# A change to a kernel

A Trainium2 kernel in Tile. Each change is traced through the code before it is run; then its result is given, and at the end why.

## The inputs

From the reference program:

~~~python
D_MODEL = 1024
BATCH = 1
SEQ = 256
DEPTH = 1
CHUNK = 64
Q_BLOCK = 128
N_MEM = 256
MIX_WIDTH = D_MODEL
FOX_WIDTH = MIX_WIDTH // 2
HGRN_WIDTH = MIX_WIDTH - FOX_WIDTH
FOX_HEAD_DIM = 64
FOX_HEADS = FOX_WIDTH // FOX_HEAD_DIM
HGRN_KEY_DIM = 128
HGRN_HEADS = HGRN_WIDTH // HGRN_KEY_DIM
HGRN_VAL_DIM = HGRN_WIDTH // HGRN_HEADS
X_HEADS = 4
X_HEAD_DIM = D_MODEL // X_HEADS
D_FF = 4 * D_MODEL
EPS = 1e-6
SPLITS = (FOX_WIDTH, FOX_WIDTH, FOX_WIDTH, FOX_HEADS, HGRN_WIDTH, HGRN_WIDTH, HGRN_WIDTH, HGRN_WIDTH)
IN_COLS = sum(SPLITS)
MEM_TOKENS = 256
N_MEM_HEADS = 4
DH_MEM = 128
MEM_WIDTH = N_MEM_HEADS * DH_MEM
N_DIFF_HEADS = 8
DH_DIFF = 64
DIFF_Q_WIDTH = N_DIFF_HEADS * 2 * DH_DIFF
DIFF_V_WIDTH = N_DIFF_HEADS * 2 * DH_DIFF
POOL_WINDOWS = (2, 4, 8, 16)
POOL_GROUPS = len(POOL_WINDOWS)
POOL_GROUP_WIDTH = 128
POOL_WIDTH = POOL_GROUPS * POOL_GROUP_WIDTH
N_BRANCHES = 3
D_FF_2 = 2816
CONV_WIDTH = 3
NORM_EPS = 1e-6
_drawn_inputs = setup_inputs
def setup_inputs(seed=0):
    out = dict(first_inputs(seed))
    for name, value in second_inputs(seed + 1).items():
        if name != "x":
            out[name + "_2"] = value
    return out
def setup_inputs(seed=0):
    import zlib
    import numpy as np
    out = dict(_drawn_inputs(seed))
    spreads = {}
    factors = {'norm_mix_g': 2.892,
     'hgrn_lb_logits': 8.0,
     'hgrn_norm_g': 5.323,
     'norm_x_g': 8.0,
     'norm_mem_g': 8.0,
     'lambda_q1_2': 64.0,
     'lambda_k1_2': 3.225,
     'lambda_q2_2': 22.04,
     'norm_mem_2': 8.0,
     'conv_b_2': 3.411,
     'norm_ff_g': 8.0,
     'lambda_k2_2': 8.0,
     'subln_g_2': 8.0,
     'pool_scale_2': 8.0}
    for name, (base, spread) in spreads.items():
        noise = np.random.default_rng([zlib.crc32(name.encode()), seed]).standard_normal(out[name].shape)
        drawn = base * np.exp(spread * noise) if base else spread * noise
        out[name] = __import__('jax').numpy.asarray(drawn.astype(out[name].dtype))
    for name, factor in factors.items():
        out[name] = (out[name] * factor).astype(out[name].dtype)
    return out
~~~

## The kernel

This version passes the check below. Parts that the changes do not touch are left out, as marked.

~~~python
from contextlib import ExitStack
import numpy as np
import concourse.bass as bass
import concourse.tile as tile
from concourse import mybir
from concourse.masks import make_identity
from concourse._compat import with_exitstack
F32 = mybir.dt.float32
F32R = mybir.dt.float32r
BF16 = mybir.dt.bfloat16
U8 = mybir.dt.uint8
AF = mybir.ActivationFunctionType
ALU = mybir.AluOpType
AX = mybir.AxisListType
P = 128
T = 256
D = 1024
EPS = 1e-6
NEG = -1e30
LEVELS = (1, 2, 4, 8, 16, 32)
N_RAW = 3
N_SPLIT = 6
HALVES = (slice(0, 512), slice(512, D))
TILES = (slice(0, P), slice(P, 3 * P))
class Granule:
    def __init__(self, src, nk, ncol, by_col):
        self.src, self.nk, self.ncol, self.by_col = src, nk, ncol, by_col
        self.raw, self.parts = None, [None, None]
@with_exitstack
def two_blocks(ctx: ExitStack, tc: tile.TileContext, a: dict, out: bass.AP):
    nc = tc.nc
    ctx.enter_context(tc.manual_schedule(engines={mybir.EngineType.PE}))
    const = ctx.enter_context(tc.tile_pool(name="const", bufs=1))
    wraw = ctx.enter_context(tc.tile_pool(name="wraw", bufs=N_RAW))
    wspl = ctx.enter_context(tc.tile_pool(name="wspl", bufs=N_SPLIT))
    gpool = ctx.enter_context(tc.tile_pool(name="gpool", bufs=2))
    ppool = ctx.enter_context(tc.tile_pool(name="ppool", bufs=2))
    small = ctx.enter_context(tc.tile_pool(name="small", bufs=16))
    dram = ctx.enter_context(tc.tile_pool(name="dram", bufs=1, space=bass.MemoryType.DRAM))
    psum = ctx.enter_context(tc.tile_pool(name="psum", bufs=2, space=bass.MemoryType.PSUM))
    V, S, G, PE = nc.vector, nc.scalar, nc.gpsimd, nc.tensor
    uid = [0]
    def nm(base):
        uid[0] += 1
        return f"{base}_{uid[0]}"
    h = const.tile([P, 2, D], F32, name="h")
    xh = const.tile([P, 8, T], F32, name="xh")
    xl = const.tile([P, 8, T], F32, name="xl")
    mh = const.tile([P, 8, T], F32, name="mh")
    ml = const.tile([P, 8, T], F32, name="ml")
    eh = const.tile([P, 8, T], F32, name="eh")
    el = const.tile([P, 8, T], F32, name="el")
    R = [const.tile([P, 2048], F32, name=f"r{i}") for i in range(6)]
    XT, MT, ME = (xh, xl), (mh, ml), (eh, el)
    def mm_t():
        return psum.tile([P, 512], F32, tag="mm", name=nm("mm"))
    def tp_t():
        return psum.tile([P, 512], F32, tag="tp", name=nm("tp"))
    def s_t():
        return psum.tile([P, 512], F32, tag="s", name=nm("s"), bufs=4)
    def sm_t():
        return small.tile([P, 8], F32, tag="sm", name=nm("sm"))
    def p_t():
        return ppool.tile([P, 768], F32, tag="P", name=nm("P"))
    def pt_t():
        return ppool.tile([P, 768], F32, tag="PT", name=nm("PT"))
    def r32(ap):
        return ap.bitcast(F32R)
    def gain(name):
        g = gpool.tile([P, D], F32, tag="g", name=nm("g"))
        ap = a[name]
        row = ap if len(ap.shape) == 2 else ap.rearrange("(o d) -> o d", o=1)
        nc.sync.dma_start(g, row.to_broadcast([P, D]))
        return g
    stream = []
    prog = []
    later = []
    at_dma, at_split, n_used = [0], [0], [0]
    def feed():
        while at_dma[0] < len(stream) and at_split[0] >= 2 * (at_dma[0] - N_RAW + 1):
            g = stream[at_dma[0]]
            g.raw = wraw.tile([P, g.nk, g.ncol], F32, tag="w", name=nm("w"))
            src = g.src.rearrange("(k p) c -> p k c", p=P)
            nc.sync.dma_start(g.raw, src)
            at_dma[0] += 1
    def split_next(pieces=None, low=V):
        g, i = stream[at_split[0] // 2], at_split[0] % 2
        if g.by_col:
            c = g.ncol // 2
            src, shape = g.raw[:, :, i * c:(i + 1) * c], [P, g.nk, c]
        else:
            k = g.nk // 2
            src, shape = g.raw[:, i * k:(i + 1) * k, :], [P, k, g.ncol]
        hi = wspl.tile(shape, F32R, tag="wh", name=nm("wh"))
        lo = wspl.tile(shape, F32R, tag="wl", name=nm("wl"))
        g.parts[i] = (hi, lo)
        at_split[0] += 1
        if pieces is None:
            S.copy(hi, src)
            low.tensor_tensor(lo, src, hi.bitcast(F32), op=ALU.subtract)
        else:
            k = shape[1] // 2
            for p in (np.s_[:, 0:k, :], np.s_[:, k:, :]):
                def piece(p=p):
                    S.copy(hi[p], src[p])
                    V.tensor_tensor(lo[p], src[p], hi[p].bitcast(F32), op=ALU.subtract)
                pieces.append(piece)
        feed()
    def pump(lead=N_SPLIT - 1):
        if at_split[0] < 2 * len(stream) and at_split[0] < n_used[0] + lead:
            split_next()
    def part(g, i, low=V):
        while g.parts[i] is None:
            assert at_split[0] < n_used[0] + N_SPLIT
            split_next(low=low)
        return g.parts[i]
    def release():
        n_used[0] += 1
    def place(fn, gran=None, pieces=()):
        if gran is not None:
            stream.append(gran)
        prog.append((fn, list(pieces)))
    def run(units, at=None):
        at = at or {}
        for i, (fn, gran) in enumerate(units):
            place(fn, gran, at.get(i, ()))
    def do(*pieces):
        prog.append((None, list(pieces)))
    def emit():
        for fn, pieces in prog:
            evac = fn() if fn is not None else None
            todo = later[:]
            later.clear()
            for f in todo:
                f()
            if fn is not None:
                pump()
            if evac is not None:
                evac()
            for f in pieces:
                f()
    def then(*fns):
        def go():
            fns[0]()
            if fns[1:]:
                then(*fns[1:])
        later.append(go)
    def mm3(o, lh, ll, rh, rl, first, last, rl_last=False):
        PE.matmul(o, lh, rh, start=first, stop=False)
        if rl_last:
            PE.matmul(o, ll, rh, start=False, stop=False)
        PE.matmul(o, lh, rl, start=False, stop=last and rl_last)
        if not rl_last:
            PE.matmul(o, ll, rh, start=False, stop=last)
    def a_units(src, xt, evac, nk=8):
        g = Granule(src, nk, 2048 // nk, True)
        st = {}
        def block(o, b, w, c):
            for k in range(nk):
                mm3(o[:, b * T:(b + 1) * T], w[0][:, k, c], w[1][:, k, c],
                    r32(xt[0][:, k, :]), r32(xt[1][:, k, :]), k == 0, k == nk - 1)
        def unit(i):
            w = part(g, i)
            if nk == 8:
                if i == 0:
                    st["o"] = mm_t()
                block(st["o"], i, w, slice(0, P))
                release()
                return (lambda: evac(0, st["o"])) if i else None
            else:
                o = mm_t()
                for b in range(2):
                    block(o, b, w, slice(b * P, (b + 1) * P))
                release()
                return lambda: evac(i, o)
        return [(lambda: unit(0), g), (lambda: unit(1), None)]
    def b_part(w, xt, t, k0, o, first, last):
        tok = slice(t * P, (t + 1) * P)
        for k in range(2):
            mm3(o, r32(xt[0][:, k0 + k, tok]), r32(xt[1][:, k0 + k, tok]), w[0][:, k, :], w[1][:, k, :],
                first and k == 0, last and k == 1)
    def b_units(src, xt, evac):
        gs_ = [Granule(src[kq * 512:(kq + 1) * 512, :], 4, 512, False) for kq in range(2)]
        st = {}
        def unit(i):
            if i == 0:
                st["o"] = [mm_t(), mm_t()]
            w = part(gs_[i // 2], i % 2)
            for t in range(2):
                b_part(w, xt, t, 2 * i, st["o"][t], i == 0, i == 3)
            release()
            def ev():
                for t in range(2):
                    evac(t, st["o"][t])
            return ev if i == 3 else None
        return [(lambda i=i: unit(i), gs_[i // 2] if i % 2 == 0 else None) for i in range(4)]
    def cols(w, c0, g):
        return w[:, c0 + g * 256:c0 + (g + 1) * 256]
    def ev_to(dst, scale=None):
        def ev(i, o):
            if scale is None:
                V.tensor_copy(dst, o)
            else:
                S.mul(dst, o, scale)
        return ev
    def grid(w, c0, n, dst, scale=None, xt=XT):
        u = []
        for g in range(n):
            u += a_units(cols(w, c0, g), xt, ev_to(dst[:, g * 512:(g + 1) * 512], scale))
        return u
    def rows(w, c0, n, dst, xt=XT):
        u = []
        for i in range(n):
            u += b_units(w[:, c0 + i * 512:c0 + (i + 1) * 512], xt,
                         lambda t, o, i=i: (V.tensor_copy if t else S.copy)(dst[:, t, i * 512:(i + 1) * 512], o))
        return u
    half = const.tile([P, 1], F32, name="half")
    one = const.tile([P, 1], F32, name="one")
    def power(v, n):
        r = sm_t()
        G.tensor_tensor(r[:, :n], v[:, :n], half.to_broadcast([P, n]), op=ALU.pow)
        return r
    def square(src, acc, eng=S):
        junk = small.tile([P, 512], BF16, tag="junk", name=nm("junk"), bufs=2)
        if eng is S:
            S.activation(junk, src, AF.Square, scale=1.0 / 32, accum_out=acc)
        else:
            V.scalar_tensor_tensor(junk, src, 1.0 / 1024, src, op0=ALU.mult, op1=ALU.mult, accum_out=acc)
    def rstd_row(ss):
        v = sm_t()
        V.tensor_scalar(v[:, 0:1], ss[:, 0:1], ss[:, 1:2], EPS, op0=ALU.add, op1=ALU.add)
        return power(v, 1)
    def scale_row(dst, src, r, g):
        for n in range(2):
            V.scalar_tensor_tensor(dst[:, HALVES[n]], src[:, HALVES[n]], r[:, 0:1], g[:, HALVES[n]],
                                   op0=ALU.mult, op1=ALU.mult)
    def xn_half(t):
        return R[4][:, t * D:(t + 1) * D]
    def split_to(dst, sl, src, scale=None):
        hi, lo = dst
        if scale is None:
            S.copy(r32(hi[sl]), src)
            V.tensor_tensor(r32(lo[sl]), src, hi[sl], op=ALU.subtract)
        else:
            S.activation(r32(hi[sl]), src, AF.Copy, scale=scale)
            V.scalar_tensor_tensor(r32(lo[sl]), src, scale, hi[sl], op0=ALU.mult, op1=ALU.subtract)
    def turn_rows(xn, t, dst, tile=tp_t):
        for c in range(2):
            o = tile()
            for k in range(4):
                kk = 4 * c + k
                PE.transpose(o[:, k * P:(k + 1) * P], xn[:, kk * P:(kk + 1) * P], ident)
            split_to(dst, np.s_[:, 4 * c:4 * c + 4, t * P:(t + 1) * P],
                     o.rearrange("p (k t) -> p k t", k=4))
    def turn_causal(pm):
        o = tp_t()[:, 0:384]
        for i in range(3):
            PE.transpose(o[:, i * P:(i + 1) * P], pm[:, i * P:(i + 1) * P], ident)
        return o
# ... lines 260 to 279 left out
        def norm():
            V.reciprocal(rs[:, 0:2], sums[:, 0:2])
            for t in range(2):
                V.tensor_scalar(pm[:, t, :], pm[:, t, :], rs[:, t:t + 1], None, op0=ALU.mult)
        then(norm)
        return pm
    def turn_full(pm):
        o = tp_t()
        for m in range(2):
            for t in range(2):
                PE.transpose(o[:, m * T + t * P:m * T + (t + 1) * P], pm[:, t, m * P:(m + 1) * P], ident)
        pt = pt_t()[:, 0:512]
        S.copy(pt, o)
        return pt.rearrange("p (m t) -> p m t", m=2)
    class Heads:
        def __init__(self, score, turn, pv):
            self.f, self.p, self.t = (score, turn, pv), {}, {}
        def S(self, i):
            def go():
                self.p[i] = self.f[0](i)
            return go
        def T(self, i):
            def go():
                self.t[i] = self.f[1](self.p.pop(i))
            return go
        def V(self, i):
            def go():
                self.f[2](i, self.t.pop(i))
            return go
    class Tail:
        def __init__(self, t, o, g):
            self.t, self.o, self.g, self.ss = t, o, g, sm_t()
            self.h, self.x = h[:, t, :], xn_half(t)
        def half(self, n):
            hn = self.h[:, HALVES[n]]
            V.tensor_tensor(hn, self.o[n], hn, op=ALU.add)
            self.sum_times(hn, n)
        def sum_times(self, src, n):
            square(src, self.ss[:, n:n + 1])
            if n:
                self.r = rstd_row(self.ss)
            self.times(src, n, 0)
        def times(self, src, n, i):
            V.tensor_tensor(self.x[:, HALVES[n]], src, self.g[i][:, HALVES[n]], op=ALU.mult)
        def scale(self, dst, r):
            for n in range(2):
                V.tensor_scalar(dst[:, HALVES[n]], self.x[:, HALVES[n]], r[:, 0:1], None, op0=ALU.mult)
        def renorm(self):
            ss = sm_t()
            for n in range(2):
                square(self.h[:, HALVES[n]], ss[:, n:n + 1])
            r = rstd_row(ss)
            for n in range(2):
                self.times(self.h[:, HALVES[n]], n, 1)
            self.scale(self.x, r)
        def finish(self):
            self.scale(self.x, self.r)
        def turn(self):
            turn_rows(self.x, self.t, XT)
    class BlockEnd(Tail):
        def finish(self):
            self.scale(self.h, self.r)
            self.renorm()
    class PostNorm(Tail):
        def half(self, n):
            self.sum_times(self.o[n], n)
        def scale(self, dst, r):
            V.tensor_scalar(dst[:, HALVES[0]], self.x[:, HALVES[0]], r[:, 0:1], None, op0=ALU.mult)
            S.mul(dst[:, HALVES[1]], self.x[:, HALVES[1]], r[:, 0:1])
        def add(self, c):
            V.scalar_tensor_tensor(self.h[:, c], self.x[:, c], self.r[:, 0:1], self.h[:, c],
                                   op0=ALU.mult, op1=ALU.add)
        def finish(self):
            for n in range(2):
                self.add(HALVES[n])
            self.renorm()
# ... lines 356 to 366 left out
    def end_stage(tails, close, fill, lead=None):
        def first():
            for _ in range(2):
                pump(N_SPLIT)
            close(0)()
            tails()[0].finish()
        def second():
            close(1)()
            tails()[1].finish()
# ... lines 376 to 382 left out
    def out_stage(src, xt, tail, gains, fill=(), at=None, lead=None):
        at = at or {}
        held = (2, 3) if lead is not None else ()
# ... lines 386 to 404 left out
        def close(t):
            def go():
                for n, j in ([(0, j) for j in held] if t else []) + [(1, j) for j in range(4)]:
                    if held and (t, n, j) == (1, 1, 3):
                        st["tails"][0].turn()
                    b_part(part(gr[n, j // 2], j % 2), xt, t, 2 * j, st["o"][t][n], j == 0, j == 3)
                    if t == 1:
                        release()
                    if t == 1 and n == 0 and j == 3:
                        st["tails"][t].half(0)
                st["tails"][t].half(1)
            return go
        end_stage(lambda: st["tails"], close, fill, lead)
    def ffn(ng, up, w_down, tail, gains, fill=(), hold=2, ahead=2):
        st = {}
        ups = [up(i) for i in range(ng)]
        gr = [Granule(w_down[i * 256:(i + 1) * 256, :], 2, D, False) for i in range(ng)]
        def start():
            st["o"] = [[s_t(), s_t()] for _ in range(2)]
            st["g"] = gains()
            st["tails"] = [tail(t, st["o"][t], st["g"]) for t in range(2)]
        def down(i, k, t, n):
            w, y = part(gr[i], k), ups[i][1]
            tok = slice(t * P, (t + 1) * P)
            mm3(st["o"][t][n], r32(y[0][:, k, tok]), r32(y[1][:, k, tok]),
                w[0][:, 0, HALVES[n]], w[1][:, 0, HALVES[n]], i == 0 and k == 0, i == ng - 1 and k == 1)
        def unit(i, k):
            for t in range(2):
                for n in range(2):
                    down(i, k, t, n)
            release()
        for i in range(-ahead, ng):
            if i == 0:
                do(start)
            if i + ahead < ng:
                run(ups[i + ahead][0])
            if i < 0:
                continue
            if i < ng - hold:
                for k in range(2):
                    place(lambda i=i, k=k: unit(i, k), gr[i] if k == 0 else None)
            else:
                stream.append(gr[i])
        def close(t):
            def go():
                for n in range(2):
                    for i in range(ng - hold, ng):
                        for k in range(2):
                            down(i, k, t, n)
                            if t == 1 and n == 1:
                                release()
                    st["tails"][t].half(n)
            return go
        end_stage(lambda: st["tails"], close, fill)
    ident = const.tile([P, P], F32, name="ident")
    causal = const.tile([P, T], BF16, name="causal")
    dist = const.tile([P, T], F32, name="dist")
    lvl = const.tile([P, 512], U8, name="lvl")
    vt = const.tile([P, 190], F32, name="vt")
    lamv = const.tile([P, 4, 64], F32, name="lamv")
    lam = const.tile([P, 4], F32, name="lam")
    lbc = const.tile([P, 8], F32, name="lbc")
    fbias = const.tile([8, 1], F32, name="fbias")
    cnt = const.tile([P, 4, 16], F32, name="cnt")
    pw = const.tile([P, 4, P], F32, name="pw")
    negF = dram.tile([8, T], F32, name="negF")
    nlam = lam[:, 2:3]
    pool_scale = vt[:, 8:12]
    conv_b = vt[:, 12:56]
    conv_w = (vt[:, 102:146], vt[:, 146:190], vt[:, 56:100])
    hgrn_g = vt[:, 100:101]
    subln_g = vt[:, 101:102]
    w_in = a["w_in"][0]
    rt = const.tile([P, 2], F32, name="rt")
    rB = R[3][:, 1792:2048]
    rB2 = rB.unsqueeze(1).to_broadcast([P, 2, T])
    def start():
        xin = a["x"][0].rearrange("(t p) d -> p t d", p=P)
        grow = R[5][0:8, 0:P]
        nc.scalar.dma_start(grow, a["norm_mix_g"][0].rearrange("(k p) -> k p", p=P))
        w0 = stream[0]
        w0.raw = wraw.tile([P, w0.nk, w0.ncol], F32, tag="w", name=nm("w"))
        src = w0.src.rearrange("(k p) c -> p k c", p=P)
        nc.sync.dma_start(h[:, 0, :], xin[:, 0, :])
        for k in range(2):
            nc.sync.dma_start(w0.raw[:, k, :], src[:, k, :])
        nc.sync.dma_start(h[:, 1, :], xin[:, 1, :])
        nc.sync.dma_start(w0.raw[:, 2:4, :], src[:, 2:4, :])
        at_dma[0] = 1
        feed()
        V.memset(half, -0.5)
        V.memset(one, 1.0)
        make_identity(nc, ident)
        g = const.tile([P, 8], F32, name="g8")
        o = mm_t()[:, 0:P]
        for _ in range(8):
            PE.matmul(o, ident, ident, start=True, stop=True)
        go = mm_t()[:, 0:8]
        PE.transpose(go, grow, ident[0:8, 0:8])
        V.tensor_copy(g, go)
        pieces = []
        for _ in range(2):
            split_next(pieces)
        def turn(t):
            o = [s_t(), s_t()]
            for k in range(8):
                PE.transpose(o[k // 4][:, k % 4 * P:(k % 4 + 1) * P], h[:, t, k * P:(k + 1) * P], ident)
            for k in range(8):
                split_to(XT, np.s_[:, k, t * P:(t + 1) * P], o[k // 4][:, k % 4 * P:(k % 4 + 1) * P], g[:, k:k + 1])
                if k % 2 and len(pieces) > 2 * (1 - t):
                    pieces.pop(0)()
        for t in range(2):
            turn(t)
            fv_part(0, t)
        release()
        ss = [sm_t(), sm_t()]
        for t in range(2):
            for n in range(2):
                square(h[:, t, HALVES[n]], ss[t][:, n:n + 1], (S, V)[n])
            V.tensor_copy(rt[:, t:t + 1], rstd_row(ss[t])[:, 0:1])
        st1 = ppool.tile([P, 768], F32, tag="P", name="st1")
        st2 = ppool.tile([P, 768], F32, tag="P", name="st2")
        nc.sync.dma_start(st1[0:8, :P], a["hgrn_lb_logits"].rearrange("l (c p) -> (l c) p", p=P))
        nc.sync.dma_start(st1[8:12, :P], a["pool_scale_2"][0].rearrange("(c p) -> c p", p=P))
        nc.sync.dma_start(st1[12:56, :P], a["conv_b_2"][0].rearrange("(c p) -> c p", p=P))
        nc.sync.dma_start(st1[56:100, :P], a["conv_w_2"][0, 2].rearrange("(c p) -> c p", p=P))
        nc.sync.dma_start(st1[100:101, :P], a["hgrn_norm_g"])
        nc.sync.dma_start(st1[101:102, :P], a["subln_g_2"])
        nc.sync.dma_start(st2[0:88, :P], a["conv_w_2"][0, 0:2].rearrange("l (c p) -> (l c) p", p=P))
        lvlf = ppool.tile([P, 768], F32, tag="PT", name="lvlf")
        def vectors():
            pv = tp_t()
            PE.transpose(pv[:, 0:102], st1[0:102, :P], ident[0:102, 0:102])
            PE.transpose(pv[:, 102:190], st2[0:88, :P], ident[0:88, 0:88])
            V.tensor_copy(vt, pv[:, 0:190])
            lb, oml, lbt, lbm = sm_t(), sm_t(), sm_t(), sm_t()
            V.tensor_tensor(lbm[:, 0:4], vt[:, 0:4], vt[:, 4:8], op=ALU.max)
            V.tensor_tensor(lbt[:, 0:4], vt[:, 0:4], lbm[:, 0:4], op=ALU.subtract)
            V.tensor_tensor(lbt[:, 4:8], vt[:, 4:8], lbm[:, 0:4], op=ALU.subtract)
            S.activation(lb, lbt, AF.Exp)
            V.tensor_tensor(oml[:, 0:4], lb[:, 0:4], lb[:, 4:8], op=ALU.add)
# ... lines 546 to 548 left out
        def tables():
            V.tensor_copy(lvl, lvlf[:, 0:512])
            V.tensor_scalar(causal, dist, -1000.0, NEG, op0=ALU.is_lt, op1=ALU.mult)
            G.memset(attn, 0.0)
        def row_factors():
            ones, diag = R[4][:, 0:P], R[4][:, P:3 * P]
            G.memset(ones, 1.0)
            for t in range(2):
                V.tensor_scalar(diag[:, t * P:(t + 1) * P], ident, rt[:, t:t + 1], None, op0=ALU.mult)
            o = s_t()[:, 0:T]
            PE.matmul(o, ones, diag, start=True, stop=True)
            V.tensor_copy(rB, o)
        def load_tables():
            nc.sync.dma_start(lvlf[:, 0:512], a["c_lvl"])
            nc.sync.dma_start(fbias, a["fox_f_bias"].rearrange("o h -> h o"))
            nc.sync.dma_start(dist, a["c_dist"])
        def load_later():
            for i, n in enumerate(("lambda_q1_2", "lambda_q2_2", "lambda_k1_2", "lambda_k2_2")):
                nc.sync.dma_start(lamv[:, i, :], a[n].to_broadcast([P, 64]))
            nc.sync.dma_start(cnt, a["c_cnt"])
            nc.sync.dma_start(pw, a["pool_w_2"][0].rearrange("g c d -> c g d"))
        def difference():
            V.tensor_tensor(lamv[:, 0:2, :], lamv[:, 0:2, :], lamv[:, 2:4, :], op=ALU.mult)
            V.tensor_reduce(lam[:, 0:2], lamv[:, 0:2, :], axis=AX.X, op=ALU.add)
            S.activation(lam[:, 0:2], lam[:, 0:2], AF.Exp)
            V.tensor_tensor(nlam, lam[:, 1:2], lam[:, 0:1], op=ALU.subtract)
            V.tensor_scalar(nlam, nlam, -0.2, None, op0=ALU.add)
        start.vectors, start.tables, start.difference = vectors, tables, difference
        start.load_tables, start.load_later, start.row_factors = load_tables, load_later, row_factors
    def start_in_order():
        with tc.manual_schedule():
            start()
    stream.append(Granule(w_in[0:512, 1024:1544], 4, 520, False))
    do(start_in_order)
    f_, q_ = R[0][:, 0:1024], R[0][:, 1024:2048]
    k_, gs = R[1][:, 0:1024], R[1][:, 1024:2048]
    fq = R[2][:, 0:1024].rearrange("p (j t) -> p j t", j=4)
    fk = R[2][:, 1024:2048].rearrange("p (j t) -> p j t", j=4)
    fv = R[3][:, 0:1024].rearrange("p (t c) -> p t c", t=2)
    gi = R[3][:, 1024:2048].rearrange("p (t c) -> p t c", t=2)
    attn = R[4][:, 0:1024]
    def ev_gf(g):
        def ev(i, o):
            s = slice(g * 512, (g + 1) * 512)
            V.tensor_tensor(f_[:, s].rearrange("p (b t) -> p b t", b=2), o.rearrange("p (b t) -> p b t", b=2), rB2,
                            op=ALU.mult)
            S.activation(f_[:, s], f_[:, s], AF.Sigmoid)
            def rest():
                for b in range(2):
                    j = 2 * g + b
                    sj = slice(j * T, (j + 1) * T)
                    V.tensor_scalar(f_[:, sj], f_[:, sj], lbc[:, 4 + j:5 + j], lbc[:, j:j + 1],
                                    op0=ALU.mult, op1=ALU.add)
                G.tensor_scalar(k_[:, s], f_[:, s], -1.0, 1.0, op0=ALU.mult, op1=ALU.add)
            then(rest)
        return ev
    def ev_token(dst, scale=None, silu=False):
        def ev(i, o):
            d, o = (x.rearrange("p (b t) -> p b t", b=2) for x in (dst, o))
            if scale is None:
                V.tensor_tensor(d, o, rB2, op=ALU.mult)
            else:
                V.scalar_tensor_tensor(d, o, scale, rB2, op0=ALU.mult, op1=ALU.mult)
            if silu:
                S.activation(dst, dst, AF.Silu)
        return ev
# ... lines 615 to 621 left out
    def chunks():
        return [(c * 4 + j, slice(j * T + c * P, j * T + (c + 1) * P)) for c in range(2) for j in range(4)]
    def later_blocks(b):
        s = s_t()
        for i, x in chunks():
            q2 = q_[:, x].rearrange("p (n two h) -> p n two h", two=2, h=b)[:, :, 1, :]
            o = s[:, i * 64:(i + 1) * 64].rearrange("p (n h) -> p n h", h=b)
            if b == 64:
                PE.matmul(o[0:64, 0, :], k_[:, x.start:x.start + 64], q2[:, 0, :], start=True, stop=True)
            else:
                PE.matmul(o, k_[:, x], q2, start=True, stop=True)
        return s
    def decay(b):
        n = 512 // b
        f = "p (n two h) -> p n two h"
        tv = Tl[b].rearrange("p (n two) -> p n two", two=2)
        qr = q_.rearrange(f, two=2, h=b)[:, :, 1, :]
        kl = k_.rearrange(f, two=2, h=b)[:, :, 0, :]
        V.tensor_tensor(qr, qr, tv[:, :, 0:1].to_broadcast([P, n, b]), op=ALU.mult)
        V.tensor_tensor(kl, kl, tv[:, :, 1:2].to_broadcast([P, n, b]), op=ALU.mult)
        if b < 64:
            V.tensor_tensor(Tl[2 * b].unsqueeze(2), tv[:, :, 0:1], tv[:, :, 1:2], op=ALU.mult)
    def at_c(c):
        return attn[:, c * 512:(c + 1) * 512]
    def lev_diag():
        s = [s_t(), s_t()]
        for i, x in chunks():
            PE.matmul(s[i // 4][:, i % 4 * P:(i % 4 + 1) * P], k_[:, x], q_[:, x], start=True, stop=True)
        V.tensor_tensor(q_, q_, f_, op=ALU.mult)
        f = "p (g t) -> p g t"
        for c in range(2):
            V.copy_predicated(at_c(c).rearrange(f, g=4), lvl[:, 384:512].unsqueeze(1).to_broadcast([P, 4, P]),
                              s[c].rearrange(f, g=4))
# ... lines 655 to 666 left out
    def lev64():
        s = later_blocks(64)
        decay(64)
        V.tensor_copy(attn.rearrange("p (g t) -> p g t", g=8)[0:64, :, 64:P],
                      s[0:64, :].rearrange("p (g t) -> p g t", g=8))
    def lev128():
        s = s_t()
        for j in range(4):
            PE.matmul(s[:, j * P:(j + 1) * P], k_[:, j * T:j * T + P], q_[:, j * T + P:(j + 1) * T],
                      start=True, stop=True)
        S.copy(offd, s)
    levels = [lev_diag] + [lambda i=i: lev(i) for i in range(6)] + [lev64, lev128]
    def h_out(c):
        def go():
            o = s_t()
            for j in range(4):
                oj = o[:, j * P:(j + 1) * P]
                js = slice(j * P, (j + 1) * P)
                if c == 1:
                    PE.matmul(oj, offd[:, js], gi[:, 0, js], start=True, stop=False)
                PE.matmul(oj, at_c(c)[:, js], gi[:, c, js], start=(c == 0), stop=True)
            ss, v = sm_t(), sm_t()
            sq = pt_t()[:, 0:512]
            S.activation(sq, o, AF.Square)
            f = "p (j v) -> p j v"
            st = {}
            def sums():
                V.tensor_reduce(ss[:, 0:4], sq.rearrange(f, j=4), axis=AX.X, op=ALU.add)
                V.tensor_scalar(v[:, 0:4], ss[:, 0:4], 1.0 / P, EPS, op0=ALU.mult, op1=ALU.add)
                st["r"] = power(v, 4)
            def scale():
                V.tensor_tensor(at_c(c).rearrange(f, j=4), o.rearrange(f, j=4),
                                st["r"][:, 0:4].unsqueeze(2).to_broadcast([P, 4, P]), op=ALU.mult)
                G.tensor_tensor(at_c(c), at_c(c), gs[:, c * 512:(c + 1) * 512], op=ALU.mult)
            then(sums, scale)
        return go
    def h_turn(c):
        def go():
            o = tp_t()
            for j in range(4):
                PE.transpose(o[:, j * P:(j + 1) * P], at_c(c)[:, j * P:(j + 1) * P], ident)
            split_to(MT, np.s_[:, 4:8, c * P:(c + 1) * P], o.rearrange("p (k t) -> p k t", k=4), hgrn_g)
        return go
    ff = []
    fv_g = [stream[0], Granule(w_in[512:D, 1024:1544], 4, 520, False)]
    fv_o = []
    def fv_part(i, t):
        if len(fv_o) == t:
            fv_o.append((mm_t(), tp_t()))
        w = part(fv_g[i // 2], i % 2)
        tok = slice(t * P, (t + 1) * P)
        for k in range(2):
            for c in range(2):
                cs = slice(c * 260, (c + 1) * 260)
                mm3(fv_o[t][c][:, 0:260], r32(xh[:, 2 * i + k, tok]), r32(xl[:, 2 * i + k, tok]),
                    w[0][:, k, cs], w[1][:, k, cs], i == 0 and k == 0, i == 3 and k == 1, True)
    def fv_unit(i):
        for t in range(2):
            fv_part(i, t)
        release()
        def ev():
            for t in range(2):
                o, r = fv_o[t], rt[:, t:t + 1]
                ff.append(sm_t())
                for dst, src in ((fv[:, t, 0:260], o[0][:, 0:260]), (ff[t], o[1][:, 252:260]),
                                 (fv[:, t, 260:512], o[1][:, 0:252])):
                    if t:
                        V.tensor_scalar(dst, src, r, None, op0=ALU.mult)
                    else:
                        S.mul(dst, src, r)
        return ev if i == 3 else None
    fox_bias = [x.rearrange("p (e c) -> p e c", e=2) for x in
                (R[3][:, 1024:1792], R[0][:, 512:1280], R[0][:, 1280:2048], R[1][:, 0:768])]
    def forget():
        o = s_t()[0:8, 0:T]
        for t in range(2):
            PE.transpose(o[:, t * P:(t + 1) * P], ff[t], ident)
        z = p_t()[0:8, :].rearrange("p (i t) -> p i t", i=3)
        V.tensor_scalar(z[:, 0, :], o, fbias, None, op0=ALU.add)
# ... lines 746 to 750 left out
        def cum():
            V.tensor_tensor(z[:, 0, :], z[:, 1, :], z[:, 0, :], op=ALU.subtract)
            V.memset(z[:, 1, :], 0.0)
            V.tensor_tensor_scan(z[:, 2, :], z[:, 0, :], z[:, 1, :], 0.0, op0=ALU.add, op1=ALU.add)
        then(cum, lambda: nc.sync.dma_start(negF, z[:, 2, :]))
    def load_bias(*pairs):
        def go():
            for p in pairs:
                row = negF[2 * p:2 * p + 2, :].rearrange("(o e) t -> o e t", o=1)
                nc.sync.dma_start(fox_bias[p][:, :, 0:P], row[:, :, 0:P].to_broadcast([P, 2, P]))
                nc.sync.dma_start(fox_bias[p][:, :, P:3 * P], row.to_broadcast([P, 2, T]))
            def mask():
                for p in pairs:
                    for e in range(2):
                        b = fox_bias[p][:, e, :].rearrange("p (n s) -> p n s", n=3)[:, 0:3:2, :]
                        G.tensor_tensor(b, b, causal[:, P:T].unsqueeze(1).to_broadcast([P, 2, P]), op=ALU.add)
            then(lambda: None, mask)
        return go
    def fox_scores(p):
        s = [s_t(), s_t()]
        for t in range(2):
            tile = TILES[t]
# ... lines 773 to 777 left out
        def norm():
            rs = sm_t()
            V.reciprocal(rs[:, 0:4], sums[:, 0:4])
            for e in range(2):
                for i in range(2):
                    eng = V if i else G
                    eng.tensor_scalar(pm[:, e, TILES[i]], pm[:, e, TILES[i]], rs[:, 2 * e + i:2 * e + i + 1], 1.0,
                                      op0=ALU.mult, op1=ALU.mult)
        then(norm)
        return pm
    def fox_turn(pm):
        pt = pt_t().rearrange("p (e c) -> p e c", e=2)
        for e in range(2):
            o = turn_causal(pm[:, e, :])
            if e:
                V.tensor_copy(pt[:, e, :], o)
            else:
                S.copy(pt[:, e, :], o)
        return pt
    def fox_pv(p, pt):
        o = tp_t()[:, 0:T]
        for e in range(2):
            hd = 2 * p + e
            oe = o[64 * e:64 * e + 64, :]
            vs = slice(hd * 64, hd * 64 + 64)
            PE.matmul(oe[:, 0:P], fv[:, 0, vs], pt[:, e, 0:P], start=True, stop=True)
            PE.matmul(oe[:, P:T], fv[:, 0, vs], pt[:, e, P:T], start=True, stop=False)
            PE.matmul(oe[:, P:T], fv[:, 1, vs], pt[:, e, T:3 * P], start=False, stop=True)
        split_to(MT, np.s_[:, p, :], o)
# ... lines 807 to 809 left out
        def load():
            src = a[name][0].rearrange("(t p) d -> p t d", p=P)
            st["g"] = gain(gname)
            for t in range(2):
                nc.sync.dma_start(xs[t], src[:, t, :])
        def sums(t):
            def go():
                ss = sm_t()
                for n in range(2):
                    square(xs[t][:, HALVES[n]], ss[:, n:n + 1])
                def mean():
                    st["r"] = rstd_row(ss)
                then(mean, lambda: scale_row(xs[t], xs[t], st["r"], st["g"]))
            return go
# ... lines 824 to 842 left out
    at = {
        2: [lambda: start.load_tables()], 3: [lambda: start.row_factors()], 4: [lambda: start.vectors()], 5: [forget],
        8: [load_bias(0)], 7: [lambda: start.tables()], 11: [lambda: start.load_later()],
        13: [levels[0], m_load], 14: [levels[1]], 15: [levels[2], lambda: start.difference()], 16: [levels[3], m_s0],
        17: [levels[4]], 18: [levels[5], m_s1], 19: [levels[6]], 20: [levels[7]], 21: [levels[8], fox.S(0)],
        22: [load_bias(1, 2, 3)], 23: [fox.T(0)], 24: [fox.S(1)], 25: [fox.V(0), m_t0],
# ... lines 849 to 855 left out
    def x_scores(hd):
        s = s_t().rearrange("p (t m) -> p t m", t=2)
        for t in range(2):
            for c in range(2):
                j = 2 * hd + c
                PE.matmul(s[:, t, :], xq[:, j, t * P:(t + 1) * P], xkT[:, j, :], start=(c == 0), stop=(c == 1))
        return full_softmax(s)
    def x_pv(hd, pt):
        o = tp_t()
        for c in range(2):
            cs = slice(hd * 256 + c * P, hd * 256 + (c + 1) * P)
            for m in range(2):
                PE.matmul(o[:, c * T:(c + 1) * T], xv[:, m, cs], pt[:, m, :], start=(m == 0), stop=(m == 1))
        split_to(MT, np.s_[:, 2 * hd:2 * hd + 2, :], o.rearrange("p (c t) -> p c t", c=2))
# ... lines 870 to 882 left out
    def y_tiles(i):
        f = "p (q k t) -> p q k t"
        v = R[i % 4][:, 0:1024].rearrange(f, q=2, k=2)
        y = MT[i // 2 % 2].rearrange("p k t -> p (k t)")[:, i % 2 * 1024:(i % 2 + 1) * 1024].rearrange(f, q=2, k=2)
        return v[:, 0], v[:, 1], y[:, 0], y[:, 1]
    w1 = a["w1"][0]
    def up1(i):
        ra, tt, yh, yl = y_tiles(i)
        def ev(_, o):
            S.activation(ra, o.rearrange("p (k t) -> p k t", k=2), AF.Relu)
            S.activation(r32(yh), ra, AF.Square)
            G.tensor_tensor(tt, ra, ra, op=ALU.mult)
            then(lambda: V.tensor_tensor(r32(yl), tt, yh, op=ALU.subtract))
        return a_units(cols(w1, 0, i), XT, ev), (yh, yl)
    ffn(16, up1, a["w2"][0], BlockEnd, lambda: [gain("final_norm_g"), gain("norm_mix_pre_2")], fill_mv)
    w2i = a["w_in_2"][0]
    QM, UP, GT = 3584, 3072, 4096
# ... lines 900 to 907 left out
    def gates(br):
        u_ = []
        for g in range(4):
            dst = gate[:, g * 512:(g + 1) * 512]
            def ev(i, o, dst=dst):
                S.activation(dst, o, AF.Sigmoid)
            u_ += a_units(cols(w2i, GT + br * D, g), XT, ev)
        return u_
    def m_scores(hd):
        s = s_t().rearrange("p (t m) -> p t m", t=2)
        for t in range(2):
            PE.matmul(s[:, t, :], qm[:, hd, t * P:(t + 1) * P], mk[:, hd, :], start=True, stop=True)
        return full_softmax(s)
    def m_pv(hd, pt):
        o = tp_t()[:, 0:T]
        for m in range(2):
            PE.matmul(o, mv[:, m, hd * P:(hd + 1) * P], pt[:, m, :], start=(m == 0), stop=(m == 1))
        split_to((oh, ol), np.s_[:, hd, :], o)
    def pool_window(g):
        def go():
            w = 2 << g
            tmp = [R[4][:, 1024:1280], R[4][:, 1280:1536]]
            src = u[:, g, :]
            n, i = 1, 0
            while n < w:
                dst = pl[:, g, :] if 2 * n == w else tmp[i % 2]
                G.tensor_copy(dst[:, 0:n], src[:, 0:n])
                G.tensor_tensor(dst[:, n:T], src[:, n:T], src[:, 0:T - n], op=ALU.add)
                src = dst
                i += 1
                n *= 2
            d = pl[:, g, :]
            G.tensor_tensor(d[:, 0:16], d[:, 0:16], cnt[:, g, :], op=ALU.mult)
            then(lambda: None, lambda: V.scalar_tensor_tensor(d, d, 1.0 / w, u[:, g, :],
                                                              op0=ALU.mult, op1=ALU.subtract))
        return go
    def pool_mix(g):
        def go():
            o = tp_t()[:, 0:T]
            PE.matmul(o, pw[:, g, :], pl[:, g, :], start=True, stop=True)
            split_to((ph, pl_), np.s_[:, g, :], o, pool_scale[:, g:g + 1])
        return go
    def ev_branch(c0, first, final=False):
        def ev(i, o):
            s = slice(c0 + i * 512, c0 + (i + 1) * 512)
            if first:
                V.tensor_tensor(mix[:, s], o, gate[:, s], op=ALU.mult)
                return
            V.tensor_tensor(gate[:, s], o, gate[:, s], op=ALU.mult)
            G.tensor_tensor(mix[:, s], mix[:, s], gate[:, s], op=ALU.add)
            if final:
                j = s.start // T
                then(lambda: split_to(XT, np.s_[:, j:j + 2, :], mix[:, s].rearrange("p (k t) -> p k t", k=2)))
        return ev
    def branch(w, xt, first):
        u_ = []
        for c in range(2):
            u_ += a_units(w[:, c * 512:(c + 1) * 512], xt, ev_branch(c * D, first), nk=4)
        return u_
# ... lines 967 to 978 left out
    def d_scores(hd):
        bias = small.tile([P, T], BF16, tag="bias", name=nm("bias"), bufs=2)
# ... lines 981 to 1001 left out
    def d_turn_p(pm):
        o = turn_causal(pm[:, 0, :])
        pt = pt_t()[:, 0:384]
        S.copy(pt, o)
        return pt
    def d_pv(hd, pt):
        o = tp_t()[:, 0:T]
        hs = slice(hd * P, (hd + 1) * P)
        PE.matmul(o[:, 0:P], pt[:, 0:P], vd[:, 0, hs], start=True, stop=True)
        PE.matmul(o[:, P:T], pt[:, P:T], vd[:, 0, hs], start=True, stop=False)
        PE.matmul(o[:, P:T], pt[:, T:3 * P], vd[:, 1, hs], start=False, stop=True)
        V.tensor_copy(ao[:, :, hs], o.rearrange("p (t v) -> p t v", t=2))
    def d_norm(q4):
        def go():
            hs = slice(q4 * 512, (q4 + 1) * 512)
            ss, v = sm_t(), sm_t()
            f = "p (j v) -> p j v"
            sq = [qd[:, q4 * D + t * 512:q4 * D + (t + 1) * 512] for t in range(2)]
            for t in range(2):
                S.activation(sq[t], ao[:, t, hs], AF.Square)
            st = {}
            def sums():
                for t in range(2):
                    V.tensor_reduce(ss[:, 4 * t:4 * t + 4], sq[t].rearrange(f, j=4), axis=AX.X, op=ALU.add)
                V.tensor_scalar(v, ss, 1.0 / P, EPS, op0=ALU.mult, op1=ALU.add)
                st["r"] = power(v, 8)
            def scale():
                r = st["r"]
                V.tensor_scalar(r, r, 0.8, None, op0=ALU.mult)
                for t in range(2):
                    av = ao[:, t, hs].rearrange(f, j=4)
                    V.tensor_tensor(av, av, r[:, 4 * t:4 * t + 4].unsqueeze(2).to_broadcast([P, 4, P]), op=ALU.mult)
            then(sums, scale)
        return go
    def d_turn(q4, t):
        def go():
            o = tp_t()
            for j in range(4):
                c = q4 * 512 + j * P
                PE.transpose(o[:, j * P:(j + 1) * P], ao[:, t, c:c + P], ident)
            split_to(MT, np.s_[:, 4 * q4:4 * q4 + 4, t * P:(t + 1) * P], o.rearrange("p (k t) -> p k t", k=4),
                     subln_g)
        return go
# ... lines 1045 to 1066 left out
    g_psum = [[None, None], [None, None]]
    def lead(t, turn):
        def unit():
            for c in range(2):
                g_psum[c][t] = s_t() if c else mm_t()
                n = 2 if c else 4
                for i in range(n):
                    if t == 0 and (c, i) == (1, 1):
                        turn()
                    b_part(part(g_lead[2 * c + i // 2], i % 2, G if (c, i) == (0, 3) else V), XT, t, 2 * i, g_psum[c][t],
                           i == 0, i == 3)
                    if t == 1:
                        release()
            return lambda: S.copy(g_rows[:, 0, t, :], g_psum[0][t])
        prog.append((unit, []))
        if t == 0:
            stream.extend(g_lead[0:3])
    def lead_rest(i):
        def unit():
            w = part(g_lead[3], i)
            for t in range(2):
                b_part(w, XT, t, 4 + 2 * i, g_psum[1][t], False, i == 1)
            release()
            def evac():
                for t in range(2):
                    S.copy(g_rows[:, 1, t, :], g_psum[1][t])
            return evac if i else None
        return unit
    out_stage(a["w_out_2"][0], XT, PostNorm, lambda: [gain("norm_mix_post_2"), gain("norm_ffn_pre_2")], lead=lead)
    def conv(o, y, j0):
        for b in range(2):
# ... lines 1098 to 1106 left out
    def up2(i):
        yg, yv, yh, yl = y_tiles(i)
        def ev_g(_, o):
            conv(o, yg, 2 * i)
            then(lambda: S.activation(yg, yg, AF.Gelu_apprx_tanh))
        def ev_v(_, o):
            conv(o, yv, 22 + 2 * i)
            G.tensor_tensor(yv, yg, yv, op=ALU.mult)
            def split():
                S.copy(r32(yh), yv)
                V.tensor_tensor(r32(yl), yv, yh, op=ALU.subtract)
            then(lambda: None, split)
        def turn_g():
            o = tp_t()
            for b in range(2):
                for t in range(2):
                    PE.transpose(o[:, b * T + t * P:b * T + (t + 1) * P],
                                 g_rows[:, i // 2, t, (i % 2 * 2 + b) * P:(i % 2 * 2 + b + 1) * P], ident)
            ev_g(0, o)
        units = a_units(cols(wu, F2, i), XT, ev_v)
        if i < 4:
            if i == 1:
                units = [(lead_rest(0), g_lead[3]), (lead_rest(1), None)] + units
            first = units[0][0]
            units[0] = (lambda: (first(), turn_g)[1], units[0][1])
            return units, (yh, yl)
        return a_units(cols(wu, 0, i), XT, ev_g) + units, (yh, yl)
    ffn(11, up2, a["w_down_2"][0], Last, lambda: [gain("norm_ffn_post_2")])
    emit()
def _constants():
    t = np.arange(P)[:, None]
    d = t + P - np.arange(T)[None, :]
    dist = np.where(d >= 0, -d, -1e38).astype(np.float32)
    lvl = np.zeros((P, 512), np.float32)
    for i, b in enumerate(LEVELS):
        pair = np.repeat(np.arange(64 // b), b)[None, :]
        lvl[:, 64 * i:64 * (i + 1)] = (t // b) == 2 * pair
    lvl[:, 384:512] = np.eye(P)
    cnt = np.zeros((P, 4, 16), np.float32)
    for g in range(4):
        w = 2 << g
        cnt[:, g, :] = w / np.minimum(np.arange(16) + 1, w)
    return {"c_dist": dist, "c_lvl": lvl, "c_cnt": cnt}
_INS = ['x', 'mem', 'norm_mix_g', 'w_in', 'fox_f_bias', 'hgrn_lb_logits', 'hgrn_norm_g', 'w_out',
# ... lines 1151 to 1155 left out
def kernel(**inputs):
    import numpy as _np
    import concourse.bacc as _bacc
    import concourse.tile as _tile
    from concourse import mybir as _mybir
    from concourse.bass_utils import run_bass_kernel_spmd as _run
    nc = _bacc.Bacc("TRN2", target_bir_lowering=False, num_devices=1)
    arrays, args = {}, {}
    values = {name: inputs[name] for name in _INS}
    values.update(_constants())
    for name, value in values.items():
        v = _np.ascontiguousarray(value)
        arrays[f"in_{name}_dram"] = v
        args[name] = nc.dram_tensor(
            f"in_{name}_dram", v.shape, _mybir.dt.from_np(v.dtype), kind="ExternalInput").ap()
    out = nc.dram_tensor("out_0_dram", (1, T, D), F32, kind="ExternalOutput").ap()
    with _tile.TileContext(nc) as tc:
        two_blocks(tc, args, out)
    r = _run(nc, [arrays], core_ids=[0])
    return r.results[0]["out_0_dram"]
~~~

## The check

Each version is built for the chip and then run in the instruction-level simulator with its race detector on. The run must end, and the outputs must be finite and agree with the reference within bounds. A version can fail by a data race, a semaphore race, a deadlock, NaN or inf, wrong values, a read of memory that it has not written, or a refusal by the build. The simulator fills memory that was never written with NaN and refuses most reads of bytes that still belong to an earlier tile. Tile gives a tile its slot at its first write; tiles of one tag take their slots in the order in which the code first writes them, while other ready work may be reordered; a deadlock over slots is found when the kernel is built.

## Change 1, to the kernel above

~~~diff
--- before.py
+++ after.py
@@ -1,4 +1,4 @@
-from contextlib import ExitStack
+from contextlib import ExitStack, contextmanager, nullcontext
 import numpy as np
 import concourse.bass as bass
 import concourse.tile as tile
@@ -103,7 +103,7 @@
             for p in (np.s_[:, 0:k, :], np.s_[:, k:, :]):
                 def piece(p=p):
                     S.copy(hi[p], src[p])
-                    V.tensor_tensor(lo[p], src[p], hi[p].bitcast(F32), op=ALU.subtract)
+                    low.tensor_tensor(lo[p], src[p], hi[p].bitcast(F32), op=ALU.subtract)
                 pieces.append(piece)
         feed()
     def pump(lead=N_SPLIT - 1):
@@ -126,19 +126,39 @@
             place(fn, gran, at.get(i, ()))
     def do(*pieces):
         prog.append((None, list(pieces)))
-    def emit():
-        for fn, pieces in prog:
-            evac = fn() if fn is not None else None
-            todo = later[:]
-            later.clear()
-            for f in todo:
-                f()
-            if fn is not None:
-                pump()
-            if evac is not None:
-                evac()
-            for f in pieces:
-                f()
+    ordered = (mybir.EngineType.Activation, mybir.EngineType.DVE, mybir.EngineType.Pool,
+               mybir.EngineType.SP)
+    @contextmanager
+    def in_order():
+        body = nc.cur_bb.bb.instructions
+        n = len(body)
+        yield
+        body = nc.cur_bb.bb.instructions
+        last = {}
+        for i, ins in enumerate(body):
+            if ins.engine not in ordered:
+                continue
+            if i >= n and ins.engine in last:
+                tc.add_manual_dep(ins, last[ins.engine].name,
+                                  mybir.DependencyInfo(mybir.DependencyClass.NoSync, mybir.DependencyReason.DATA),
+                                  reason="in_order")
+            last[ins.engine] = ins
+    def emit(first=0):
+        for i, (fn, pieces) in enumerate(prog):
+            with (in_order() if i < first else nullcontext()):
+                evac = fn() if fn is not None else None
+                todo = later[:]
+                later.clear()
+                for f in todo:
+                    f()
+                if fn is not None and i >= first:
+                    pump()
+                if evac is not None:
+                    evac()
+                if fn is not None and i < first:
+                    pump()
+                for f in pieces:
+                    f()
     def then(*fns):
         def go():
             fns[0]()
@@ -478,7 +498,17 @@
     rt = const.tile([P, 2], F32, name="rt")
     rB = R[3][:, 1792:2048]
     rB2 = rB.unsqueeze(1).to_broadcast([P, 2, T])
+    def split_x(i, t):
+        for k in (2 * i, 2 * i + 1):
+            split_to(XT, np.s_[:, k, t * P:(t + 1) * P], start.xo[t][k % 4][:, k // 4 * P:(k // 4 + 1) * P],
+                     start.g[:, k:k + 1])
+    def factor(t):
+        ss = sm_t()
+        for n in range(2):
+            square(h[:, t, HALVES[n]], ss[:, n:n + 1], (S, V)[n])
+        V.tensor_copy(rt[:, t:t + 1], rstd_row(ss)[:, 0:1])
     def start():
+        start.xo = []
         xin = a["x"][0].rearrange("(t p) d -> p t d", p=P)
         grow = R[5][0:8, 0:P]
         nc.scalar.dma_start(grow, a["norm_mix_g"][0].rearrange("(k p) -> k p", p=P))
@@ -493,6 +523,7 @@
         at_dma[0] = 1
         feed()
         V.memset(half, -0.5)
+        S.copy(rt[:, 0:1], half)
         V.memset(one, 1.0)
         make_identity(nc, ident)
         g = const.tile([P, 8], F32, name="g8")
@@ -502,26 +533,25 @@
         go = mm_t()[:, 0:8]
         PE.transpose(go, grow, ident[0:8, 0:8])
         V.tensor_copy(g, go)
+        start.g = g
         pieces = []
-        for _ in range(2):
-            split_next(pieces)
-        def turn(t):
-            o = [s_t(), s_t()]
+        for low in (V, G):
+            split_next(pieces, low)
+        for t in range(2):
+            xo = [s_t() for _ in range(4)]
             for k in range(8):
-                PE.transpose(o[k // 4][:, k % 4 * P:(k % 4 + 1) * P], h[:, t, k * P:(k + 1) * P], ident)
-            for k in range(8):
-                split_to(XT, np.s_[:, k, t * P:(t + 1) * P], o[k // 4][:, k % 4 * P:(k % 4 + 1) * P], g[:, k:k + 1])
-                if k % 2 and len(pieces) > 2 * (1 - t):
-                    pieces.pop(0)()
-        for t in range(2):
-            turn(t)
+                PE.transpose(xo[k % 4][:, k // 4 * P:(k // 4 + 1) * P], h[:, t, k * P:(k + 1) * P], ident)
+            start.xo.append(xo)
+            split_x(0, t)
+            if t == 0:
+                for piece in pieces[0:2]:
+                    piece()
             fv_part(0, t)
         release()
-        ss = [sm_t(), sm_t()]
-        for t in range(2):
-            for n in range(2):
-                square(h[:, t, HALVES[n]], ss[t][:, n:n + 1], (S, V)[n])
-            V.tensor_copy(rt[:, t:t + 1], rstd_row(ss[t])[:, 0:1])
+        split_x(1, 0)
+        pieces[2]()
+        split_x(1, 1)
+        pieces[3]()
         st1 = ppool.tile([P, 768], F32, tag="P", name="st1")
         st2 = ppool.tile([P, 768], F32, tag="P", name="st2")
         nc.sync.dma_start(st1[0:8, :P], a["hgrn_lb_logits"].rearrange("l (c p) -> (l c) p", p=P))
@@ -575,11 +605,8 @@
             V.tensor_scalar(nlam, nlam, -0.2, None, op0=ALU.add)
         start.vectors, start.tables, start.difference = vectors, tables, difference
         start.load_tables, start.load_later, start.row_factors = load_tables, load_later, row_factors
-    def start_in_order():
-        with tc.manual_schedule():
-            start()
     stream.append(Granule(w_in[0:512, 1024:1544], 4, 520, False))
-    do(start_in_order)
+    do(start)
     f_, q_ = R[0][:, 0:1024], R[0][:, 1024:2048]
     k_, gs = R[1][:, 0:1024], R[1][:, 1024:2048]
     fq = R[2][:, 0:1024].rearrange("p (j t) -> p j t", j=4)
@@ -724,6 +751,10 @@
         for t in range(2):
             fv_part(i, t)
         release()
+        if i < 3:
+            for t in range(2):
+                split_x(i + 1, t)
+            factor(i - 1)
         def ev():
             for t in range(2):
                 o, r = fv_o[t], rt[:, t:t + 1]
@@ -1132,7 +1163,7 @@
             return units, (yh, yl)
         return a_units(cols(wu, 0, i), XT, ev_g) + units, (yh, yl)
     ffn(11, up2, a["w_down_2"][0], Last, lambda: [gain("norm_ffn_post_2")])
-    emit()
+    emit(9)
 def _constants():
     t = np.arange(P)[:, None]
     d = t + P - np.arange(T)[None, :]
~~~

### Trace

1. The diff, hunk by hunk.
 - Imports: `contextmanager`, `nullcontext`.
 - `split_next` pieces: the subtract into `lo[p]` moves from `V` to `low` (tag "wl", SBUF).
 - `in_order`, `emit(first)`: NoSync edges chain each instruction on ACT, DVE, Pool and SP behind the previous one of its engine. `pump()` moves after `evac()` for the first entries.
 - `split_x(i, t)`: splits k = 2i, 2i+1 from `start.xo[t][k % 4]` into XT. `factor(t)` writes `rt[:, t:t+1]`.
 - `start`: `start.xo = []`, and `S.copy(rt[:, 0:1], half)`.
 - Main part of `start`: `split_next(pieces, low)` for (V, G); four `s_t()` tiles per t (PSUM tag "s"); `split_x(0, t)`, `fv_part(0, t)`, then `split_x(1, ...)` and the remaining pieces. The squares leave.
 - `do(start)` replaces `start_in_order`, so `tc.manual_schedule()` over all engines is gone.
 - `fv_unit`: for i < 3, `split_x(i + 1, t)` and `factor(i - 1)`.
 - `emit(9)`.

2. Pool operand check. `low.tensor_tensor(lo[p], src[p], hi[p].bitcast(F32), ...)` with `low=G` has `raw`, `hi` and `lo` all in SBUF. Pool touches no PSUM here. `part` already passes G for such a subtract in `lead`. The closure takes `low` from its own `split_next` call, so pieces 0,1 use V and 2,3 use G. Closed.

3. Are the weight halves written before use? Pieces 0 and 1 run at t = 0 before `fv_part(0, 0)`, which takes `part(fv_g[0], 0)`. Pieces 2 and 3 write half 1, first read in `fv_unit(1)`, after `start`. Both halves are written in code order before their reads. Closed.

4. XT rows. `fv_part(i, t)` reads `xh[:, 2 * i + k, tok]`, k = 0, 1. For i = 0: rows 0,1, from `split_x(0, t)`. For i = 1: rows 2,3, from `split_x(1, t)` in `start`. For i = 2: rows 4,5, from `split_x(2, t)` in `fv_unit(1)`. For i = 3: rows 6,7, from `split_x(3, t)` in `fv_unit(2)`. Every row has its writer earlier in the code.

5. `rt`. `S.copy(rt[:, 0:1], half)` reads `half` after `V.memset(half, -0.5)`, and `factor(0)` overwrites it. `factor(0)` runs in `fv_unit(1)`, `factor(1)` in `fv_unit(2)`. The readers in the printed lines are the evac of `fv_unit(3)` and `row_factors` at position 3, later in the code if the three fv units lead the list; the placement of those units is left out. The left-out lines are not guessed at.

6. PSUM tag "s". `s_t` is `psum.tile([P, 512], F32, tag="s", ..., bufs=4)`: 4 banks beside 2 "mm" and 2 "tp", all 8. The old `start` took 2 tiles per t, 4 in all, so no slot had to come back inside `start`. The new line `xo = [s_t() for _ in range(4)]` sits in `for t in range(2)`, giving 8 tiles over 4 slots. Does a slot come back before t = 1 needs it?

7. First trip, t = 0. Transposes k = 0..7 write `xo[k % 4][:, k // 4 * P ...]`: tile 0 takes k = 0 and 4, tile 1 takes 1 and 5, tile 2 takes 2 and 6, tile 3 takes 3 and 7. All four slots are full. The readers of tile 0 are `split_x(0, 0)` (k = 0) and `split_x(2, 0)` (k = 4). Tile 1: `split_x(0, 0)` and `split_x(2, 0)`. Tiles 2 and 3: `split_x(1, 0)` (k = 2, 3) and `split_x(3, 0)` (k = 6, 7).

8. Second trip, t = 1. The first transpose, k = 0, is the first write of the fifth "s" tile. It needs a slot from the first four. A slot is released only after all its tile's accessors. The earliest possible release is tile 0 or 1 after `split_x(2, 0)`, traced in `fv_unit(1)`. The tiles 2 and 3 wait for `split_x(3, 0)`, in `fv_unit(2)`.

9. Can `split_x(2, 0)` run before those transposes? By data alone it could: it reads `xo[0][0]` and `xo[0][1]`, already written, and `g`, and writes XT rows 4 and 5, not yet read. So the fault depends on the engine order. `split_x` with a scale issues `S.activation(r32(hi[sl]), ...)` on ACT and then `V.scalar_tensor_tensor` on DVE.

10. The order. `start` is entry 0 of `prog`, under `in_order()` since 0 < 9. Every ACT and DVE instruction in it is chained to its predecessor. ACT sequence: `split_x(0, 0)`, pieces 0,1, `split_x(0, 1)`, `split_x(1, 0)`, piece 2, `split_x(1, 1)`, piece 3, then `split_x(2, 0)` of `fv_unit(1)`. Is that last one in the chain too? `last` is rebuilt from the whole body at each entry, so the first ACT instruction of a following entry hangs on the last one of `start`. `fv_unit(1)` must fall in the first nine: the `at` table has `forget`, which reads `ff` from the evac of `fv_unit(3)`, at position 5, so `fv_unit(1)` lies before it.

11. The cycle. `split_x(0, 1)` on ACT reads `start.xo[1][0]`, so it waits for PE's transpose k = 0 of t = 1. That transpose waits for a slot of tag "s". The slot waits for the ACT and DVE reads of `split_x(2, 0)` at the earliest. Those are chained behind `split_x(0, 1)` on the same engines. PE keeps code order by the outer `manual_schedule(engines={PE})`, so no other PE work unblocks it. No instruction in the loop can start first.

12. Could direction or slot order break the loop? Tiles of one tag are first written in code order, so the fifth cannot precede the earlier ones or share their banks. The edge is from `ins` to the earlier instruction's name, meaning it follows it; the purpose is to hold code order. Data edges point the same way. The one unknown is whether the traced instructions are listed in `nc.cur_bb.bb.instructions` at that time; if none were, the order would be free and step 9 would let the build succeed. The code relies on them being listed.

13. Remaining places. `pump()` after `evac()` changes only the tracing order; the count in `at_split[0] < n_used[0] + lead` is unaffected. "mm" in `start`: o, go, then the two `fv_o` tiles; o and go have no later use and are released after `V.tensor_copy(g, go)`, as before. `sm_t` has 16 slots and `factor` uses few of them. These close.

14. Weighing. One fault stands: eight "s" tiles over four slots, with the reads that free the first four ordered behind the reads of the next four. It depends on no timing, only on the chains of `in_order`, and would be met when slots are assigned at build. The forecast is a deadlock.

Verdict before the run: it deadlocks (chance of passing: 8 in 100).

### Result

The version deadlocked.

~~~text
DeadlockException: Deadlock detected!
Tile w_10_143 (needed by I-144, InstDMACopy from kernel.py::84) is waiting for a slot of tag 'w' of pool 'wraw' (bufs=3); all of that tag's slots are held by w_1_109, w_2_115, w_3_117.
Tile s_17_179 (needed by I-183, InstMatmult from kernel.py::543) is waiting for a slot of tag 's' of pool 'psum' (bufs=4); all of that tag's slots are held by s_11_145, s_12_146, s_13_147, s_14_148.
Tile g_278_1990 (needed by I-1991, InstDMACopy from kernel.py::73) is waiting for a slot of tag 'g' of pool 'gpool' (bufs=2); all of that tag's slots are held by g_227_1691, g_83_712.
If the tiles on a line above must be live at the same time, raise bufs= for their tag or give some of them another tag.
  line 1203, in kernel: with _tile.TileContext(nc) as tc:
~~~

## Trying a fix

Step 11 found this loop: I-183 (line 543) is the t = 1, k = 0 transpose into s_17_179, the fifth "s" tile; s_11_145 to s_14_148 are the four tiles of t = 0. Two full tiles per t hold the same eight blocks.

~~~diff
--- before.py
+++ after.py
@@ -501,5 +501,5 @@
     def split_x(i, t):
         for k in (2 * i, 2 * i + 1):
-            split_to(XT, np.s_[:, k, t * P:(t + 1) * P], start.xo[t][k % 4][:, k // 4 * P:(k // 4 + 1) * P],
+            split_to(XT, np.s_[:, k, t * P:(t + 1) * P], start.xo[t][k // 4][:, k % 4 * P:(k % 4 + 1) * P],
                      start.g[:, k:k + 1])
     def factor(t):
@@ -539,7 +539,7 @@
             split_next(pieces, low)
         for t in range(2):
-            xo = [s_t() for _ in range(4)]
+            xo = [s_t(), s_t()]
             for k in range(8):
-                PE.transpose(xo[k % 4][:, k // 4 * P:(k // 4 + 1) * P], h[:, t, k * P:(k + 1) * P], ident)
+                PE.transpose(xo[k // 4][:, k % 4 * P:(k % 4 + 1) * P], h[:, t, k * P:(k + 1) * P], ident)
             start.xo.append(xo)
             split_x(0, t)
~~~

Both trips together now take four "s" tiles, exactly the four slots, so the t = 1 transposes need no early release. The next printed user, `row_factors`, likely comes after `split_x(3, 1)`. Writer and reader use the same block index, and all eight transposes of a trip precede its reads. The "w" and "g" waits should clear as consequences. The remaining risk is a second loop in the chains through entry 8, hidden until now by the first. Chance of passing: 87 in 100.

The patched version passed the check.

The run confirms that four "s" tiles for both trips let the build finish and the check pass, and that no second loop was hidden; the patched version was not run on a chip. The patch cures the fault and keeps the deferred splits, the Pool subtract and `in_order`. It gives up the spread of neighbouring k over separate banks: k = 0 and 1 now share one.

## Why change 1 failed

The deciding rule is that a slot returns only after all accessors of its tile, including reads that the code defers to later units. It comes from how Tile works. Where engine order is pinned, such a read must not stand behind one whose tile still waits for the slot that it is to free.

Before the change the old `start` took 2 + 2 tiles and read them inside `turn`, so four slots sufficed and no read was deferred.

On a chip. The build stops while the instructions are being ordered, so no program exists and nothing reaches a chip.

The trace in hindsight. Steps 6 to 11 decided it, and the patched version bears them out: with the tile count at four and the chains kept, the build succeeds.

Step 13, "changes only the tracing order": false for the first nine entries, where `in_order` turns tracing order into ACT, DVE, Pool and SP order. Step 13 also says o and go "are released after `V.tensor_copy(g, go)`"; that holds for go, while the last accessors of o are its eight `PE.matmul` calls.

Step 10 inferred the place of `fv_unit(1)` from `forget`, since the placing lines are left out. Step 12's doubt whether the chain takes effect is answered likely yes; its free-order build was not run. The trace did not foresee the `w` and `g` lines of the message, which are gone with the one fault.

To carry over. When reads of a PSUM tile are deferred to later units and engine order is pinned, count the tiles of its tag first written before the last deferred read, and check that no releasing read is chained behind a read of a tile still waiting for the slot that it is to free.
